# A change to a kernel

A Trainium2 kernel in raw Bass. Each change is traced through the code before it is run; then its result is given, and at the end why.

## The inputs

From the reference program:

~~~python
D_MODEL = 1024
BATCH = 1
SEQ = 512
DEPTH = 1
GRID_W = 64
CTX_LEN = 256
H_RET = 4
RET_DK = 128
RET_DV = 128
RET_W = H_RET * RET_DV
H_GDN = 4
GDN_DK = 128
GDN_DV = 128
GDN_W = H_GDN * GDN_DV
SHORT_CONV = 3
CHUNK = 128
ROPE_BASE = 10000.0
N_STATE = 2 * RET_W + 2 * GDN_W + 4 * H_GDN
N_QUERY = 2 * RET_W + 2 * GDN_W + 2 * D_MODEL
N_IN = N_STATE + N_QUERY
N_EXPERTS = 64
TOP_K = 8
N_GROUPS = 8
TOPK_GROUPS = 4
D_EXPERT = 256
D_SHARED = 256
ROUTED_SCALE = 2.5
EXPERT_BLOCK = 128
EPS = 1e-6
D_MIX = D_MODEL
CONV_CH = D_MIX // 2
CONV_WIDTH = 31
N_HEADS = 8
HEAD_DIM = (D_MIX - CONV_CH) // N_HEADS
ATTN_W = N_HEADS * HEAD_DIM
NA_ROWS = 8
NA_COLS = 16
QB_W = 16
KB_W = 32
N_EXPERTS_2 = 16
D_EXPERT_2 = 2048
EC_FACTOR = 2
N_MOD = 6
NEG_INF = -1e30
W_IN_COLS = 2 * CONV_CH + 3 * ATTN_W
_drawn_inputs = setup_inputs
def setup_inputs(seed=0):
    out = dict(first_inputs(seed))
    for name, value in second_inputs(seed + 1).items():
        if name != "x":
            out[name + "_2"] = value
    return out
def setup_inputs(seed=0):
    import zlib
    import numpy as np
    out = dict(_drawn_inputs(seed))
    spreads = {}
    factors = {'norm_mix_post': 3.65,
     'norm_ffn_post': 5.486,
     'ret_gn_w': 4.362,
     'gdn_norm_w': 4.1,
     'ctx_2': 3.268,
     'b_mod_2': 4.5,
     'norm_mix_g_2': 8.0,
     'conv_b_2': 8.0,
     'conv_ln_g_2': 8.0,
     'conv_ln_b_2': 8.0,
     'rpb_2': 8.0,
     'norm_ffn_g_2': 8.0}
    for name, (base, spread) in spreads.items():
        noise = np.random.default_rng([zlib.crc32(name.encode()), seed]).standard_normal(out[name].shape)
        drawn = base * np.exp(spread * noise) if base else spread * noise
        out[name] = jnp.asarray(drawn.astype(out[name].dtype))
    for name, factor in factors.items():
        out[name] = (out[name] * factor).astype(out[name].dtype)
    return out
~~~

## The kernel

This version passes the check below. Parts that the changes do not touch are left out, as marked.

~~~python
from contextlib import ExitStack
import concourse.bass as bass
import numpy as np
from concourse import mybir
ALU = mybir.AluOpType
ACT = mybir.ActivationFunctionType
F32 = mybir.dt.float32
I32 = mybir.dt.int32
U32 = mybir.dt.uint32
AX = mybir.AxisListType.X
EPS = 1e-6
NX, NC = 4, 2
# ... lines 13 to 51 left out
    cols, at = {}, 0
# ... lines 53 to 61 left out
def band_tables():
    band, row, column = [], [], []
    for b in (0, 1, 3):
# ... lines 65 to 67 left out
        row.append(kr[None, :] - qr[:, None] + 7)
        column.append(np.clip(kc[None, :] - qc[:, None] + 15, 0, 30))
    return np.stack(band), np.stack(row), np.stack(column)
# ... lines 71 to 78 left out
    def up(self, *step):
        self.n += self.unit
        assert self.total is None or self.n <= self.table[step], (step, self.n)
        if self.total is None:
            self.table[step] = self.n
        return self.sem, self.unit
    def at(self, *step):
        return self.sem, self.table[step] if self.total is not None else 0
# ... lines 87 to 105 left out
class Area:
    def __init__(self, arena, lo, hi):
        self.arena, self.at, self.hi = arena, lo, hi
    def __call__(self, n):
# ... lines 110 to 112 left out
        return self.arena[:, a:a + n]
# ... lines 114 to 121 left out
class Kernel:
    W = 53100
    def __init__(self, nc, ctx, I, out):
        self.nc, self.I, self.out = nc, I, out
        self.S = Signals(nc, ctx)
        self.arena = ctx.enter_context(nc.sbuf_tensor("arena", [128, self.W], F32))
        self.ps = [ctx.enter_context(nc.psum_tensor(f"b{i}", [128, 512], F32)) for i in range(8)]
        cst = Area(self.arena, 0, self.W)
# ... lines 130 to 135 left out
        self.R0 = cst.at
# ... lines 137 to 142 left out
        self.keep1 = ar.at
# ... lines 144 to 148 left out
        self.h2d = dram("h2d", [512, 1024], F32)
        self.h2d2 = self.h2d.rearrange("t (h d) -> (t h) d", h=2)
# ... lines 151 to 153 left out
    def area(self, lo, hi=None):
        return Area(self.arena, lo, hi or self.W)
# ... lines 156 to 159 left out
class Norm:
    def __init__(self, K, name, tiles, bufs, trash, ssc, dstT, banks, shared=True):
        self.shared = shared
        self.K, self.name, self.tiles, self.bufs, self.trash = K, name, tiles, bufs, trash
        self.ssc, self.dstT, self.banks = ssc, dstT, banks
        S = K.S
# ... lines 166 to 183 left out
    def shift(self, e, i):
        n, b = self.name, self.bufs[i % len(self.bufs)]
        e.wait_ge(*self.dve.at(n, "scaled", i))
        e.tensor_tensor(b, b, self.tiles[i][2], ALU.add).then_inc(*(self.pool if self.shared else self.dve).up(n, "row", i))
    def row(self, e, i):
        e.wait_ge(*(self.pool if self.shared else self.dve).at(self.name, "row", i))
    def transpose(self, e, i):
        n, nb, N = self.name, len(self.bufs), len(self.banks)
        self.row(e, i)
# ... lines 193 to 236 left out
    def done(self, e):
        self.out(e, len(self.tiles) - 1)
class Rows:
    def __init__(self, K, name, rows, gains, banks):
        self.K, self.name, self.rows, self.gains, self.banks = K, name, rows, gains, banks
        S = K.S
# ... lines 243 to 271 left out
    def done(self, e):
        for n, row in enumerate(self.rows):
            last = all((r[3] is None) != (row[3] is None) for r in self.rows[n + 1:])
            if last:
                e.wait_ge(*(self.act if row[3] is None else self.dve).at(self.name, n, 1))
def first_rows(K):
    S, C, I, ps, msb, HT = K.S, K.C, K.I, K.ps, K.msb, K.HT
    rows_at = K.area(K.R0, K.R0 + 4096)
    hb, trash = [rows_at(1024) for _ in range(3)], rows_at(1024)
    low, high = K.area(K.keep1, K.keep1 + 17716), K.area(K.keep1 + 27708)
# ... lines 282 to 289 left out
    K.first = dve
# ... lines 291 to 301 left out
    def act(e):
# ... lines 303 to 321 left out
        for g in (2, 3):
            r = slice(32 * g, 32 * g + 2)
            e.activation(msb[r, 0, :], ps[0][r, :], ACT.Copy).then_inc(*act_.up("row", g))
# ... lines 325 to 332 left out
    def dve_(e):
# ... lines 334 to 346 left out
        for g in (0, 1):
            r = slice(32 * g, 32 * g + 2)
            e.tensor_copy(msb[r, 0, :], ps[0][r, :]).then_inc(*dve.up("row", g))
# ... lines 350 to 359 left out
        for c, cols in enumerate((slice(0, 512), slice(512, 768))):
            for k in range(8):
                at = 2 * k + c
                e.tensor_scalar(HT[:, k, cols], HT[:, k, cols], scales[:, at:at + 1], mods[:, at:at + 1],
                                ALU.mult, ALU.add).then_inc(*dve.up("tokens", c, k))
    def pool(e):
        e.wait_ge(*dve.at("scales"))
    def pe(e):
# ... lines 368 to 384 left out
        for g in range(4):
            r = slice(32 * g, 32 * g + 2)
            e.wait_ge(*(dve if g < 2 else act_).at("row", g))
# ... lines 388 to 393 left out
def projections(K):
    S, C, I, ps, HT = K.S, K.C, K.I, K.ps, K.HT
    ar = K.area(K.keep1)
    K.FM = FM = ar(12 * 772).rearrange("p (b n) -> p b n", b=12)
    K.RK = RK = ar(3072).rearrange("p (t n) -> p t n", t=6)
    K.RV = RV = ar(3072).rearrange("p (t n) -> p t n", t=6)
    K.RQ = RQ = ar(2048).rearrange("p (t n) -> p t n", t=4)
    GABf = ar(96)
    K.GAB = GABf.rearrange("p (t n) -> p t n", t=6)
    K.keep2 = ar.at
# ... lines 404 to 410 left out
    K.lg, K.alog, K.dtb = lgs[:, 0:8], lgs[:, 8:16], lgs[:, 16:24]
# ... lines 412 to 414 left out
    K.proj_act, K.proj_dve, K.proj_pool, K.came_lg = act_, dve, pool_, came_lg
# ... lines 416 to 439 left out
    def pe(e):
        for i, (kind, ci, dst, where, _) in enumerate(groups):
            if i == 1:
                e.wait_ge(*K.first.at("tokens", 1, 7))
# ... lines 444 to 455 left out
            for k in range(8):
# ... lines 457 to 460 left out
                elif kind in "gvq":
                    f, lo, n = where
                    if i == 0:
                        e.wait_ge(*K.first.at("tokens", 0, k))
# ... lines 465 to 478 left out
    def act(e):
        e.wait_ge(*K.first.at("tokens", 1, 7))
# ... lines 481 to 488 left out
    def dve_(e):
        e.wait_ge(*K.first.at("tokens", 1, 7))
# ... lines 491 to 512 left out
    def pool(e):
        e.wait_ge(*K.first.at("tokens", 1, 7))
# ... lines 515 to 518 left out
    K.wrq, K.came_wrq = wr[0], came_w[0]
    K.rope_k = Rope(K, "k", RK)
    K.rope_q = Rope(K, "q", RQ)
    return pe, dve_, act, pool, sp
class Rope:
    def __init__(self, K, name, M):
        C, S = K.C, K.S
# ... lines 526 to 528 left out
        self.u = [K.arena[:, K.X0 + k * 1024:K.X0 + (k + 1) * 1024].rearrange("p (t h d) -> p t h d", t=4, h=4) for k in range(3)]
        h4 = M[:, 0:4, :].rearrange("p t (h z d) -> p t h z d", h=4, z=2)
        self.t1, self.t2 = h4[:, :, :, 0, :], h4[:, :, :, 1, :]
    def dve(self, e):
# ... lines 533 to 538 left out
        e.tensor_tensor(self.t2, self.t2, u[0], ALU.add).then_inc(*v.up(n, "done"))
# ... lines 540 to 546 left out
        S, I = K.S, K.I
        self.K, self.mring = K, mring
# ... lines 549 to 597 left out
def by_heads(K):
    S, FM, ps = K.S, K.FM, K.ps
    ar = K.area(K.keep2)
    ar(128), ar(36)
    K.KT = KT = ar(3072).rearrange("p (h n) -> p h n", h=4)
    K.QT = QT = ar(2048).rearrange("p (h n) -> p h n", h=4)
    K.KM = KM = ar(3072).rearrange("p (t n) -> p t n", t=6)
    K.VM = VM = ar(3072).rearrange("p (t n) -> p t n", t=6)
    K.keep3 = ar.at
    GQ = K.arena[:, K.R0:K.R0 + 2048].rearrange("p (t n) -> p t n", t=4)
# ... lines 608 to 611 left out
    K.heads_mm, K.heads_dve, K.heads_act, K.heads_pool = mm, dve, act_, pool_
# ... lines 613 to 689 left out
    def pool(e):
# ... lines 691 to 700 left out
        e.wait_ge(*K.rope_k.v.at("k", "done"))
# ... lines 702 to 706 left out
def all_of(e, *signals):
    for s in signals:
        e.wait_ge(*s.end())
def retention(K):
    S, C, ps = K.S, K.C, K.ps
    RK, RV, RQ, FM, GAB = K.RK, K.RV, K.RQ, K.FM, K.GAB
    lg, alog, dtb = K.lg, K.alog, K.dtb
    fa = K.area(K.keep1, K.keep1 + 3088)
# ... lines 715 to 722 left out
    K.keep4 = ar.at
    ra = K.area(K.R0, K.R0 + 4096)
    K.RO = RO = ra(2048).rearrange("p (t n) -> p t n", t=4)
    K.GO = ra(2048).rearrange("p (t n) -> p t n", t=4)
# ... lines 727 to 729 left out
    K.LA = LA = K.tiny(48).rearrange("p (t n) -> p t n", t=6)
    K.BE = BE = K.tiny(48).rearrange("p (t n) -> p t n", t=6)
# ... lines 732 to 735 left out
    K.ret = (mm, dve, act_, pool_)
# ... lines 737 to 753 left out
    def pe(e):
        all_of(e, K.heads_dve, K.heads_act)
        e.wait_ge(*K.rope_q.v.at("q", "done"))
# ... lines 757 to 785 left out
    def act(e):
        all_of(e, K.heads_mm, K.heads_dve, K.rope_q.v)
# ... lines 788 to 810 left out
    def dve_(e):
        all_of(e, K.heads_mm, K.heads_act)
# ... lines 813 to 815 left out
        e.tensor_tensor(DT, DT, per_col(C["up"], 4), ALU.mult).then_inc(*dve.up("dt", 0))
# ... lines 817 to 885 left out
def delta_rule(K):
    S, C, ps = K.S, K.C, K.ps
    KT, QT, KM, VM, LA, BE, GO = K.KT, K.QT, K.KM, K.VM, K.LA, K.BE, K.GO
    gw = K.area(K.keep1, K.keep2)
# ... lines 890 to 898 left out
    mring = [K.arena[:, K.keep4:K.keep4 + 1024], K.arena[:, K.keep4 + 1024:K.keep4 + 2048], gw(1024), gw(1024)]
    K.gate0 = K.arena[:, K.keep1 + 13824:K.keep1 + 17408], K.arena[:, K.keep4 + 2048:K.keep4 + 2560]
    K.came_gate0 = S.dma("wout0")
    assert K.keep1 + 17408 <= K.keep2
    rows = ModRows(K, mring, mres)
    mm, dve, act_, pool_ = S("gdn_mm"), S("gdn_dve"), S("gdn_act"), S("gdn_pool")
    K.gdn = (mm, dve, act_, pool_)
    K.modrows = rows
# ... lines 907 to 947 left out
    before = {x: order[i - 7] for i, x in enumerate(order) if i >= 7}
    def evacuated(e, x):
        n, u = x
        if u == "G":
            e.wait_ge(*dve.at(n, "rest"))
# ... lines 953 to 967 left out
    def pe(e):
        all_of(e, *K.ret)
# ... lines 970 to 1068 left out
    def act(e):
        all_of(e, *K.ret)
# ... lines 1071 to 1088 left out
    def act_large(e, n, ph):
        s, d, t = units[n]
        B = sets[n % 3]
        if ph == 0:
# ... lines 1093 to 1100 left out
            e.wait_ge(*dve.at(n, "rest"))
# ... lines 1102 to 1114 left out
    def dve_(e):
        all_of(e, *K.ret)
# ... lines 1117 to 1154 left out
    def dve_large(e, n, ph):
# ... lines 1156 to 1159 left out
        if ph == 0:
# ... lines 1161 to 1170 left out
            e.tensor_tensor(B["neg"][:, 0:4], heads(p[:, :])[:, :, endc], B["g"], ALU.subtract).then_inc(*dve.up(n, "rest"))
# ... lines 1172 to 1201 left out
                    e.tensor_copy(S_[d], p[:, :]).then_inc(*dve.up(n, "S"))
# ... lines 1203 to 1206 left out
                    e.tensor_tensor(S_[d], S_[d], p[:, :], ALU.add).then_inc(*dve.up(n, "S"))
    def pool(e):
        all_of(e, *K.ret)
# ... lines 1210 to 1243 left out
    def sp(e):
        all_of(e, *K.ret)
# ... lines 1246 to 1253 left out
def mixer_out(K):
    S, C, I, ps, HT, X = K.S, K.C, K.I, K.ps, K.HT, K.X
    RO, GO = K.RO, K.GO
    ar = K.area(K.keep1)
# ... lines 1258 to 1268 left out
    K.KFc = KFc = RYf[:, 0:1024].rearrange("p (b n) -> p b n", b=4)
    K.VTc = VTc = RYf[:, 1024:2048].rearrange("p (t n) -> p t n", t=2)
    K.A1x, K.S1x = GYf[:, 0:1024], GYf[:, 1024:2048]
    cbufs = [GT[:, i, 1024:2048] for i in range(2)]
    K.ss2 = ss2 = K.tiny(20)
    K.H2T = K.area(K.base1)(4096).rearrange("p (k n) -> p k n", k=8)
    r1, r2, r3 = K.tiny(16), K.tiny(16), K.tiny(16)
    K.ssm = ssm = K.tiny(12)
    RO3 = RO.rearrange("p t (h d) -> p (t h) d", h=4)
    GO3 = GO.rearrange("p t (h d) -> p (t h) d", h=4)
    q1 = K.arena[:, K.X0:K.X0 + 2048].rearrange("p (a d) -> p a d", a=16)
    q2 = K.arena[:, K.X0 + 2048:K.X0 + 4096].rearrange("p (a d) -> p a d", a=16)
    MT = K.area(K.keep1)(4096).rearrange("p (k n) -> p k n", k=8)
# ... lines 1282 to 1285 left out
    K.mix = (mm, dve, act_, pool_)
    K.came_rows = came_rows
# ... lines 1288 to 1295 left out
    norm = Norm(K, "ffn1", [(X[:, t, :], K.A2, K.S2, t * 128) for t in range(4)],
                [GZf[:, 0:1024], GZf[:, 1024:2048], RGf[:, 1024:2048], RGf[:, 0:1024]], RGf[:, 0:1024],
                ssm[:, 4:8], K.H2T, (0, 1, 2, 3, 6, 7, 4, 5))
    K.norm2, K.rows_first2 = norm, rows2
    came_cx, came_gain2, K.came_h2 = S.dma("cx2"), S.dma("gains2"), S.dma("h2rows")
    kept = K.came_h2
# ... lines 1302 to 1315 left out
    def sp(e):
        all_of(e, *K.gdn)
        all_of(e, K.modrows.mm, K.modrows.dve)
# ... lines 1319 to 1339 left out
        rows.done(e)
        all_of(e, K.modrows.out)
        e.dma_start(K.msb, K.modd).then_inc(*came_rows.up())
        for t in range(4):
# ... lines 1344 to 1346 left out
            e.wait_ge(*norm.pool.at("ffn1", "row", t))
            e.dma_start(K.h2d[t * 128:(t + 1) * 128, :], norm.bufs[t]).then_inc(*kept.up(t))
    def pe(e):
        all_of(e, *K.gdn[1:])
# ... lines 1351 to 1394 left out
        rows.done(e)
# ... lines 1396 to 1448 left out
    def act(e):
        all_of(e, *K.gdn)
        for n in range(6):
            if n == 2:
                all_of(e, K.modrows.out)
# ... lines 1454 to 1511 left out
    def dve_(e):
        all_of(e, *K.gdn)
# ... lines 1514 to 1556 left out
        rows.done(e)
# ... lines 1558 to 1583 left out
    def pool(e):
        all_of(e, *K.gdn)
# ... lines 1586 to 1604 left out
def experts(K):
    S, C, I, ps = K.S, K.C, K.I, K.ps
    H2T = K.H2T
    hi = K.area(K.base1 + 4096, K.keep1)
    XG = [hi(512) for _ in range(4)]
    ar = K.area(K.keep1)
# ... lines 1611 to 1615 left out
    K.after_ring = ar.at
# ... lines 1617 to 1621 left out
    rows = K.area(K.R0, K.R0 + 3072)
# ... lines 1623 to 1643 left out
    rest = [y.rearrange("(p r) d -> p r d", p=128) for y in K.yd[1:]]
# ... lines 1645 to 1681 left out
    def sp(e):
        e.wait_ge(*K.mix[0].at("k", 3))
        K.rows_first2.done(e)
# ... lines 1685 to 1687 left out
        K.norm2.done(e)
        all_of(e, K.came_h2, *K.mix)
        e.wait_ge(*dve.at("clear"))
        for i, y in enumerate(rest):
# ... lines 1692 to 1708 left out
    def pe(e):
        K.norm2.done(e)
# ... lines 1711 to 1816 left out
    def tokens_T(e, i):
# ... lines 1818 to 1821 left out
        if i == 1:
            e.wait_ge(*dve.at("slots"))
# ... lines 1824 to 1827 left out
    def act(e):
        K.norm2.done(e)
# ... lines 1830 to 1843 left out
        e.wait_ge(*dve.at("slots"))
# ... lines 1845 to 1870 left out
        up = XGT[n % 2].rearrange("p c n -> p (c n)")[:, 0:256].rearrange("p (j f) -> p j f", j=2)
# ... lines 1872 to 1883 left out
    def top8(e):
# ... lines 1885 to 1908 left out
        e.tensor_scalar(KP, KP, 4.0, None, ALU.is_lt).then_inc(*dve.up("kept"))
        e.wait_ge(*dve.now())
        e.tensor_scalar(KQ, KP, 1e30, -1e30, ALU.mult, ALU.add).then_inc(*dve.up("kept", 1))
# ... lines 1912 to 1939 left out
    def place(e):
# ... lines 1941 to 2012 left out
        e.scalar_tensor_tensor(out=GI.bitcast(I32), in0=ps[7][:, 0:160], scalar=C["below"], in1=E0, op0=ALU.add, op1=ALU.add).then_inc(*dve.up("slots"))
    def dve_(e):
        K.norm2.done(e)
        all_of(e, K.mix[0])
# ... lines 2017 to 2042 left out
    def pool(e):
        K.norm2.done(e)
        all_of(e, K.came_h2)
# ... lines 2046 to 2051 left out
        e.wait_ge(*dve.at("slots"))
        all_of(e, *began, zeroed)
# ... lines 2054 to 2076 left out
    def more(e):
        all_of(e, came_ov)
# ... lines 2079 to 2100 left out
    def ov_first(e):
        if isinstance(e, Count):
            return
        all_of(e, came_ov)
# ... lines 2105 to 2108 left out
        e.indirect_dma_start(xr, None, K.h2d2, off(gcol.bitcast(U32)), bounds_check=1023, oob_is_err=False).then_inc(o["xg"], 16)
# ... lines 2110 to 2168 left out
    K.moe = (mm, dve, act_, pool_, *yout)
    return pe, dve_, act, pool, sp
def combine(K):
    S, ps, X = K.S, K.ps, K.X
    at = K.area(K.keep1 + 8192)
    late = K.area(K.keep1 + 28672)
# ... lines 2175 to 2182 left out
    K.norm3, K.comb = norm_x, dve
    def sp(e):
        all_of(e, *K.moe)
# ... lines 2186 to 2242 left out
def projections2(K):
    S, I, ps, HT = K.S, K.I, K.ps, K.HT
    ar = K.area(K.keep1 + 2048)
    fm = lambda n: ar(4 * n).rearrange("p (b n) -> p b n", b=4)
    K.QF, K.KF = QF, KF = fm(512), fm(512)
    K.VT = VT = ar(2048).rearrange("p (t n) -> p t n", t=4)
    K.VC, K.CY, K.YCT, K.YAT = VC, CY, YCT, YAT = fm(542), fm(512), fm(512), fm(512)
    ar(128)
    table_at = {6: ar.at, 7: ar.at + 768, 4: K.keep1 + 12536, 5: K.keep1 + 13304}
# ... lines 2252 to 2256 left out
    K.keep5 = ar.at
    table_at.update({h: K.keep5 + 8192 + 768 * h for h in range(4)})
    none_at = K.keep5 + 11776
    none = K.arena[:, none_at:none_at + 256]
    whole = lambda h: K.arena[:, table_at[h]:table_at[h] + 768]
    def bias(h, v):
        a = table_at[h] + 256 * v
        m = (none_at - a) // 256
        return K.arena[:, a:none_at + 256].rearrange("p (a n) -> p a n", n=256)[:, 0:m + 1:m, :]
    K.bias = bias
    K.lnc = lnc = K.tiny(8)
    K.VP = [VT[:, g, :] for g in range(4)] + [gain[:, 0:512], gain[:, 512:1024], K.arena[:, K.keep5 + 11264:K.keep5 + 11776]]
    came_r, came_m = [S.dma(f"rpb{i}") for i in range(4)], S.dma("gnw")
    pairs = K.tiny(7).bitcast(I32)
    came_pairs, kept_v, K.came_vp = S.dma("convw"), S.dma("wrt"), S.dma("xg0")
    wr = [ar(4096), ar(4096), K.area(K.keep1 + 12504)(4096)]
    came_cw, K.came_ln, came_gain = S.dma("convw2"), S.dma("lnr"), S.dma("gains2")
    came_w = [S.dma("win2_0"), S.dma("win2_1"), S.dma("win2_2")]
    mm, dve, act_, pool_ = S("proj2_mm"), S("proj2_dve"), S("proj2_act"), S("proj2_pool")
    K.proj2 = (mm, dve, act_, pool_)
    norm = K.norm3
    K.rows_b2 = rows = Rows(K, "block2b", [(K.G1, 2, "selx", None, 0.0), (K.S2, 3, "selx", None, 0.0), (K.G2, 5, "selx", None, 0.0),
                                           (K.A2, 4, "selx", 0, 1.0)], gain.rearrange("p (n d) -> p n d", n=1), range(4, 8))
# ... lines 2280 to 2286 left out
    def sp(e):
        for ci in range(5):
            if ci == 2:
                norm.done(e)
# ... lines 2291 to 2294 left out
            if ci == 2:
# ... lines 2296 to 2298 left out
                for h in (0, 1, 2, 3, 6, 7):
                    e.dma_start(whole(h), I["rpb_2"][h]).then_inc(*came_r[h % 4].up(h))
# ... lines 2301 to 2305 left out
        for h in (4, 5):
            e.dma_start(whole(h), I["rpb_2"][h]).then_inc(*came_r[h % 4].up(h))
    def pe(e):
        for i in range(len(groups) - 1):
# ... lines 2310 to 2312 left out
            if i == 2:
                norm.transpose(e, 2)
                norm.transpose(e, 3)
                norm.done(e)
# ... lines 2317 to 2326 left out
            if 12 <= i < 16:
                rows.done(e)
# ... lines 2329 to 2344 left out
    K.proj2_last, K.proj2_out = last_part, lambda e, kind, f: e.wait_ge(*act_.at("out", number[kind, f]))
    def act(e):
        norm.done(e)
# ... lines 2348 to 2366 left out
    K.proj2_out_last = lambda e: out(e, len(groups) - 1)
    def masked(e, h):
        e.wait_ge(*came_r[h % 4].at(h + 4 if h in (2, 3) else h))
        e.scalar_tensor_tensor(out=whole(h), in0=whole(h), scalar=-1.0, in1=mask, op0=ALU.mult,
# ... lines 2371 to 2376 left out
    def dve_(e):
        norm.done(e)
# ... lines 2379 to 2399 left out
    K.conv_done = lambda e: e.wait_ge(*dve.at("tap", 3, 30))
    def pool(e):
        norm.done(e)
# ... lines 2403 to 2407 left out
        rows.done(e)
# ... lines 2409 to 2415 left out
def attention(K):
    S, I, ps = K.S, K.I, K.ps
# ... lines 2418 to 2422 left out
    K.wo = wo = [at_(4096).rearrange("p (k n) -> p k n", k=8) for _ in range(2)]
# ... lines 2424 to 2429 left out
    K.came_wo = came_wo = [S.dma("wo2_0"), S.dma("wo2_1")]
    mm, dve, act_ = S("att_mm"), S("att_dve"), S("att_act")
    proj_dve = K.proj2[1]
    K.att = (mm, dve, act_)
# ... lines 2434 to 2437 left out
    def sp(e):
        all_of(e, K.proj2[0])
        e.dma_start(wo[0], I["w_out_2"][0]).then_inc(*came_wo[0].up())
        e.wait_ge(*dve.at("low", 7, 1))
        e.dma_start(wo[1], I["w_out_2"][1]).then_inc(*came_wo[1].up())
    def pool(e):
        pass
    def pe(e):
        K.conv_done(e)
        for t in range(4):
            K.proj2_out(e, "q", t)
            for b in range(4):
                x = e.transpose(ps[4 + t][:, hs(b)], CY[:, b, hs(t)], K.ident)
            x.then_inc(*mm.up("ym", t))
        K.proj2_last(e, range(0, 4))
        K.proj2_out(e, "k", 0)
        for n in range(2):
            e.wait_ge(*act_.at("ym", 2 * n + 1))
            scores(e, n)
        K.proj2_last(e, range(4, 8))
        for n in range(N):
            if n + 2 < N:
                scores(e, n + 2)
            if n == N - 1:
                back(e)
            spread(e, n)
            if n:
                values(e, n - 1)
        values(e, N - 1)
    def scores(e, n):
        c, b = tile_of(n)
        at_k = 64 * BANDS[b]
        if n >= 2:
            e.wait_ge(*dve.at("low", n - 2, 1))
        if n % 4 == 0 and c:
            K.proj2_out(e, "k", c)
        for i in range(2):
            r = slice(64 * i, 64 * i + 64)
            e.matmul(score(n, i)[:, 0:256], QF[r, c, hs(b)], KF[r, c, at_k:at_k + 256], start=True, stop=False, skip_group_check=True)
        for i in range(2):
            r = slice(64 * i, 64 * i + 64)
            x = e.matmul(score(n, i)[:, 256:512], QF[r, c, hs(b)], KFc[r, c, :], start=False, stop=True, skip_group_check=True)
        x.then_inc(*mm.up("scores", n))
    def spread(e, n):
        e.wait_ge(*dve.at("p", n, 1))
        if n == 0:
            K.proj2_out(e, "k", 1)
        else:
            taken(e, n - 1)
        for i in range(2):
            for k in range(4):
                x = e.transpose(ps[i][:, hs(k)], SB[n % 3][:, i, hs(k)], K.ident)
            x.then_inc(*mm.up("spread", n, i))
    def taken(e, n):
        if n < N - 1:
            e.wait_ge(*act_.at("pt", n, 0))
        else:
            e.wait_ge(*dve.at("pt", n, 0))
        e.wait_ge(*dve.at("pt", n, 1))
    def values(e, n):
        c, b = tile_of(n)
        taken(e, n)
        if n == 0:
            e.wait_ge(*K.came_vp.at("pair", 6))
            K.proj2_out(e, "k", 3)
        if b == 0 and c >= 2:
            e.wait_ge(*act_.at("ya", c - 2))
        for k in range(4):
            for i in range(2):
                h = 2 * c + i
                v = VP[BANDS[b] + 2 * k] if k < 2 else VTc[:, k - 2, :]
                x = e.matmul(ps[2 + c % 2][64 * i:64 * i + 64, hs(b)], v[:, h * 64:(h + 1) * 64], PT[n % 2][:, i, k, :],
                             start=(k == 0), stop=(k == 3), skip_group_check=True)
        x.then_inc(*mm.up("values", n))
    def back(e):
        e.wait_ge(*dve.at("normed", 3))
        e.wait_ge(*dve.at("low", N - 1, 1))
        for b in range(4):
            for t in range(4):
                x = e.transpose(ps[4 + (b + 1) % 4][:, hs(t)], YM[:, t, hs(b)], K.ident)
            x.then_inc(*mm.up("back", b))
    def act(e):
# ... lines 2520 to 2527 stand in the diff
                e.activation(p, p, ACT.Exp, bias=low[:, 2 * n + i:2 * n + i + 1], scale=-1.0,
                             accum_out=z_[:, 2 * n + i:2 * n + i + 1]).then_inc(*act_.up("exp", n, i))
            if n:
                take(e, n - 1)
            if 2 <= n < 6:
                t = n - 2
                e.wait_ge(*dve.at("mean"))
                e.wait_ge(*act_.now())
                e.activation(trash, YM[:, t, :], ACT.Square, bias=m4[:, t:t + 1], accum_out=v4[:, t:t + 1]).then_inc(*act_.up("sq", t))
            if n == 6:
                e.wait_ge(*act_.at("sq", 3))
                e.activation(v4, v4, ACT.Sqrt, bias=K.eps, scale=1.0 / 512).then_inc(*act_.up("std"))
            if n >= 5 and n % 4 == 1:
                ya(e, (n - 5) // 4)
        e.wait_ge(*K.came_ln.at())
        for b in range(4):
            e.wait_ge(*mm.at("back", b))
            e.activation(YCT[:, b, :], ps[4 + (b + 1) % 4][:, :], ACT.Silu, bias=K.lnc[:, 4 + b:5 + b],
                         scale=K.lnc[:, b:b + 1]).then_inc(*act_.up("yc", b))
        ya(e, 3)
    def take(e, n):
        e.wait_ge(*mm.at("spread", n, 0))
        if n >= 2:
            e.wait_ge(*mm.at("values", n - 2))
        e.activation(PT[n % 2][:, 0, :, :], heads(ps[0][:, :]), ACT.Copy).then_inc(*act_.up("pt", n, 0))
    def ya(e, c):
        if c == 0:
            e.wait_ge(*act_.at("sq", 3))
        e.wait_ge(*mm.at("values", 4 * c + 3))
        e.activation(YAT[:, c, :].rearrange("p (r g c) -> p g r c", r=8, g=8),
                     ps[2 + c % 2][:, :].rearrange("p (g r c) -> p g r c", r=8, g=8), ACT.Copy).then_inc(*act_.up("ya", c))
    def dve_(e):
        for n in range(N + 1):
            if n < N:
                lowest(e, n)
            if n:
                divided(e, n - 1)
            if n >= 2:
                spread_out(e, n - 2, 1)
            if n == 0:
                e.wait_ge(*act_.at("ym", 3))
                e.tensor_scalar(m4, m4, -1.0 / 512, None, ALU.mult).then_inc(*dve.up("mean"))
            if n == 7:
                e.wait_ge(*act_.at("std"))
                e.reciprocal(v4, v4).then_inc(*dve.up("rstd"))
            if 8 <= n < 12:
                t = n - 8
                e.wait_ge(*dve.at("rstd"))
                e.tensor_scalar(YM[:, t, :], YM[:, t, :], m4[:, t:t + 1], v4[:, t:t + 1], ALU.add, ALU.mult).then_inc(*dve.up("normed", t))
        for i in range(2):
            spread_out(e, N - 1, i)
    def lowest(e, n):
        c, b = tile_of(n)
        e.wait_ge(*mm.at("scores", n))
        if n == 0:
            e.wait_ge(*K.proj2[3].at("none"))
            e.wait_ge(*mm.at("ym", 3))
        if n >= 3:
            e.wait_ge(*mm.at("spread", n - 3, 1))
        for i in range(2):
            h = 2 * c + i
            if b == 0:
                e.wait_ge(*proj_dve.at("table", h))
            e.tensor_tensor_reduce(out=halves(SB[n % 3][:, i, :]), in0=halves(score(n, i)[:, :]), in1=K.bias(h, KINDS[b]),
                                   scale=1.0, scalar=3.0e38, op0=ALU.add, op1=ALU.min,
                                   accum_out=low[:, 2 * n + i:2 * n + i + 1]).then_inc(*dve.up("low", n, i))
    def divided(e, n):
        z = z_[:, 2 * n:2 * n + 2]
        e.wait_ge(*act_.at("exp", n, 1))
        e.reciprocal(z, z).then_inc(*dve.up("z", n))
        e.wait_ge(*dve.at("z", n))
        for i in range(2):
            p = SB[n % 3][:, i, :]
            e.tensor_scalar(p, p, z[:, i:i + 1], None, ALU.mult).then_inc(*dve.up("p", n, i))
    def spread_out(e, n, i):
        e.wait_ge(*mm.at("spread", n, i))
        if n >= 2:
            e.wait_ge(*mm.at("values", n - 2))
        e.tensor_copy(PT[n % 2][:, i, :, :], heads(ps[i][:, :])).then_inc(*dve.up("pt", n, i))
    return pe, dve_, act, pool, sp
def mixer_out2(K):
    S, ps, X = K.S, K.ps, K.X
    YAT, YCT, wo = K.YAT, K.YCT, K.wo
    lsc = K.CY.rearrange("p b n -> p (b n)")
    otmp = [lsc[:, 0:512], lsc[:, 512:1024]]
# ... lines 2613 to 2619 stand in the diff
    mm, dve, act_ = S("out2_mm"), S("out2_dve"), S("out2_act")
    route_mm = S("ec_mm")
    K.mix2 = (mm, dve, act_)
    K.norm_f = norm = Norm(K, "ffn2", [(X[:, t, :], K.A2, K.S2, t * 128) for t in range(4)], K.H2, lsc[:, 1024:2048],
                           K.ss2[:, 8:12], H2T, range(4))
    groups = [("o", t, c) for t in range(4) for c in range(2)]
    def bank(g):
        return 5 + (2 * g[1] + g[2]) % 3
    def pe(e):
        for i, g in enumerate(groups):
            p = ps[bank(g)]
            if i >= 3:
                e.wait_ge(*dve.at(*groups[i - 3]))
            _, t, c = g
            if t == 0:
                e.wait_ge(*K.came_wo[c].at())
            if i == 0:
                e.wait_ge(*K.att[2].at("yc", 3))
            for k in range(4):
                e.matmul(p[:, :], YCT[:, k, hs(t)], wo[c][:, k, :], start=(k == 0), stop=False)
            if i == 0:
                e.wait_ge(*K.att[2].at("ya", 3))
            for k in range(4):
                x = e.matmul(p[:, :], YAT[:, k, hs(t)], wo[c][:, 4 + k, :], start=False, stop=(k == 3))
            x.then_inc(*mm.up(*g))
            if g[1]:
                if g[2]:
                    norm.transpose(e, g[1] - 1)
                elif g[1] > 1:
                    route(e, g[1] - 2)
        route(e, 2)
        norm.transpose(e, 3)
        route(e, 3)
    def route(e, t):
        norm.out(e, t)
        if t == 0:
            e.wait_ge(*K.came_wr2.at())
        for k in range(8):
            x = e.matmul(ps[4][:, t * 16:t * 16 + 16], H2T[:, k, hs(t)], wrt[:, k, :], start=(k == 0), stop=(k == 7))
        x.then_inc(*route_mm.up("route", t))
    def act(e):
        all_of(e, *K.att)
        for t in range(4):
            e.wait_ge(*dve.at("x", t, 1))
            norm.square(e, t)
            if t:
                norm.out_act(e, t - 1)
        norm.out_act(e, 3)
    def dve_(e):
        all_of(e, *K.att)
        K.rows_b2.done(e)
        for g in groups:
            _, t, c = g
            cs = slice(c * 512, (c + 1) * 512)
            e.wait_ge(*mm.at(*g))
            e.tensor_tensor(otmp[c], ps[bank(g)][:, :], K.G1[:, cs], ALU.mult).then_inc(*dve.up(*g))
            e.wait_ge(*dve.now())
            e.tensor_tensor(X[:, t, cs], X[:, t, cs], otmp[c], ALU.add).then_inc(*dve.up("x", t, c))
            if c:
                norm.scale(e, t)
                if t:
                    norm.out_dve(e, t - 1)
        norm.out_dve(e, 3)
    def pool(e):
        all_of(e, *K.att)
        norm.shifts(e)
    def nothing(e):
        pass
    return pe, dve_, act, pool, nothing
def experts2(K):
    S, C, I, ps, X = K.S, K.C, K.I, K.ps, K.X
    early = K.area(K.base1)
    slots = [early(4096) for _ in range(4)]
    ar = K.area(early.at)
    assert K.H2b is not None and early.at == K.keep1 + 10240
    HID = ar(1024).rearrange("p (c n) -> p c n", c=2)
    SIL = ar(1024).rearrange("p (c n) -> p c n", c=2)
    HT2 = [ar(1024).rearrange("p (c n) -> p c n", c=8) for _ in range(2)]
    Y2 = [ar(512) for _ in range(2)]
    ST = [ar(512) for _ in range(2)]
    assert ar.at <= K.keep1 + 16504
    ar = K.area(K.after2)
    XG, XSf = ar(1024), ar(1024)
    XS = XSf.rearrange("p (k n) -> p k n", k=8)
    msbf = K.msb.rearrange("p b n -> p (b n)")
    gfin, tokens = msbf[:, 512:1536], msbf[:, 0:512]
    used = Area(K.arena, 128, NCONST)
    in_consts = used(2048)
    G2h = used(512)
# ... lines 2709 to 2717 stand in the diff
    m4, v4 = K.tiny(4), K.tiny(4)
    spare = [K.tiny(1), K.tiny(1)]
    AE = SIL[0:16, 0, :]
    ss2 = K.ss2
    came_gf, kept = S.dma("late2"), S.dma("h2rows2")
    came = [S.dma(f"ring{i}") for i in range(NR)]
    came_xg = [S.dma("xs0"), S.dma("xs1")]
    sent = S.dma("out")
    mm, dve, act_, pool_ = S("ec_mm"), S("ec_dve"), S("ec_act"), S("ec_pool")
    norm = K.norm_f
    pieces = []
    for n in range(17):
        if n < 16:
            pieces += [(kind, n, q) for q in range(3 if n == 15 else 4) for kind in "gu"]
        if n > 0:
            pieces += [("d", n - 1, q) for q in range(4)]
        if n == 15:
            pieces[-2:-2] = [("g", 15, 3), ("u", 15, 3)]
    pieces[-1:] = [("d", 15, 3, i) for i in range(2)]
    at = {u: i for i, u in enumerate(pieces)}
    source = {"g": I["w_gate_2"], "u": I["w_up_2"], "d": I["w_down_2"]}
    sums = [ps[4]] * 15 + [ps[0]]
    free_banks = (6, 7, 2, 3, 1, 4, 5)
    late = [(n, t, hf) for n in (14, 15) for t in range(4) for hf in range(2)]
    back_to = {(n, t, hf): ps[6 + hf] for n in range(14) for t in range(4) for hf in range(2)}
    back_to.update({g: ps[free_banks[i % 7]] for i, g in enumerate(late)})
    reused = {g: late[i - 7] for i, g in enumerate(late) if i >= 7}
# ... lines 2745 to 2762 stand in the diff
                e.wait_ge(*pool_.at("g2h", 1))
            if i == 8:
                e.wait_ge(*mm.at("route", 3))
            if i >= NR:
                e.wait_ge(*mm.at("piece", pieces[i - NR]))
            weight, place = source[kind][n, q], i % NR
            if part:
# ... lines 2770 to 2775 stand in the diff
        for t in range(4):
            e.wait_ge(*dve.at("final", t))
            e.dma_start(K.out[0, t * 128:(t + 1) * 128, :], X[:, t, :]).then_inc(*sent.up(t))
        for s in S.by.values():
            if s.total:
                e.wait_ge(*s.end())
    def weights(e, u):
        i = at[u]
        e.wait_ge(*came[i % NR].at("w", i))
        return slots[i % NR]
    def pe(e):
        opened(e)
        e.wait_ge(*dve.at("aff"))
        for t in range(4):
            x = e.transpose(ps[5][0:16, hs(t)], AF[:, t, :], K.ident)
        x.then_inc(*mm.up("affT"))
        e.wait_ge(*dve.at("indices"))
        eye = K.ident[0:16, 0:16].rearrange("p (q o) -> p o q", o=2)
        for o in range(2):
            r = slice(64 * o, 64 * o + 64)
            e.matmul(ps[6][r, 0:16], IXf, K.ident[0:16, 0:16], start=True, stop=True, skip_group_check=True)
            e.matmul(ps[6][r, 16:32], TOPV, K.ident[0:16, 0:16], start=True, stop=True, skip_group_check=True)
            x = e.matmul(ps[6][r, 32:40], IXf, eye[:, o, :], start=True, stop=True, skip_group_check=True)
        x.then_inc(*mm.up("columns"))
        e.wait_ge(*dve.at("columns"))
        tokens_T(e, 0)
        for n in range(17):
            if n < 16:
                gate_up(e, n, range(3 if n == 15 else 4))
            if 0 < n < 15:
                down(e, n - 1, range(4))
            if n == 15:
                down(e, 14, (0, 1))
                gate_up(e, 15, (3,))
                down(e, 14, (2, 3))
            if n < 16:
                for c in range(2):
                    if c:
                        e.wait_ge(*dve.at("hidT", n, 0))
                    elif n:
                        e.wait_ge(*dve.at("hidT", n - 1, 1))
                    e.wait_ge(*dve.at("hid", n, 1))
                    for j in range(4):
                        x = e.transpose(ps[5][:, hs(j)], HID[:, c, hs(j)], K.ident)
                    x.then_inc(*mm.up("hidT", n, c))
            if 0 < n < 15:
                back(e, n - 1)
            if n % 2 and n < 15:
                tokens_T(e, (n + 1) // 2)
        down(e, 15, (0,))
        back(e, 14)
        down(e, 15, (1, 2, 3))
        back(e, 15)
    def tokens_T(e, q):
        e.wait_ge(*came_xg[q % 2].at(q))
        for half in range(2):
            if q:
                e.wait_ge(*dve.at("add", 2 * q - 2, 3, half))
            for j in range(4):
                x = e.transpose(ps[6 + half][:, hs(j)], XG[:, hs(half * 4 + j)], K.ident)
            x.then_inc(*mm.up("tokens", q, half))
    def gate_up(e, n, twos):
        q = n // 2
        e.wait_ge(*act_.at("tokens", q))
        e.wait_ge(*dve.at("tokens", q))
        for two in twos:
            for kind, b in (("g", 0), ("u", 2)):
                w = weights(e, (kind, n, two))
                if two == 0 and n:
                    e.wait_ge(*dve.at("hid", n - 1, 1))
                for kb in (2 * two, 2 * two + 1):
                    for u in range(4):
                        c, hf = u // 2, u % 2
                        x = e.matmul(ps[b + c][64 * hf:64 * hf + 64, :], XS[:, kb, (n % 2) * 64:(n % 2) * 64 + 64],
                                     w[kb % 2][:, u * 512:u * 512 + 512], start=(kb == 0), stop=(kb == 7), skip_group_check=True)
                x.then_inc(*mm.up("piece", (kind, n, two)))
    def down(e, n, qs):
        H, p = HT2[n % 2], sums[n]
        e.wait_ge(*dve.at("hidT", n, 1))
        if 0 < n < 15:
# ... lines 2856 to 2866 left out
    def back(e, n):
        e.wait_ge(*dve.at("st", n))
        e.wait_ge(*dve.at("y", n))
        for t in range(4):
            for hf in range(2):
# ... lines 2872 to 2879 left out
                elif n:
                    e.wait_ge(*dve.at("add", n - 1, 3, hf))
                    if n % 2 == 1:
                        e.wait_ge(*(dve if hf else act_).at("tokens", n // 2))
                else:
                    e.wait_ge(*(dve if hf else act_).at("tokens", 0))
                r = slice(64 * hf, 64 * hf + 64)
                e.matmul(back_to[n, t, hf][:, :], ST[n % 2][r, hs(t)], Y2[n % 2][r, :], start=True, stop=True).then_inc(*mm.up("back", n, t, hf))
    def act(e):
        opened(e)
# ... lines 2890 to 2909 left out
    def tokens_act(e, q):
        if q:
            e.wait_ge(*mm.at("piece", ("u", 2 * q - 1, 3)))
        e.wait_ge(*mm.at("tokens", q, 0))
        e.activation(XS[:, 0:4, :], heads(ps[6][:, :]), ACT.Copy).then_inc(*act_.up("tokens", q))
    def tokens_dve(e, q):
        if q:
            e.wait_ge(*mm.at("piece", ("u", 2 * q - 1, 3)))
        e.wait_ge(*mm.at("tokens", q, 1))
        e.tensor_copy(XS[:, 4:8, :], heads(ps[7][:, :])).then_inc(*dve.up("tokens", q))
    def dve_(e):
        opened(e)
# ... lines 2922 to 2947 left out
        e.wait_ge(*came_gf.end())
# ... lines 2949 to 2966 left out
                        e.tensor_tensor(o, o, back_to[q, t, hf][:, :], ALU.add).then_inc(*dve.up("add", q, t, hf))
# ... lines 2968 to 2980 left out
    def weighted(e, q):
# ... lines 2982 to 2985 left out
        e.tensor_scalar(ST[q % 2], tokens, ID16[:, q:q + 1], W16[:, q:q + 1], ALU.is_equal, ALU.mult).then_inc(*dve.up("st", q))
        e.wait_ge(*mm.at("piece", [u for u in pieces if u[:2] == ("d", q)][-1]))
        e.tensor_tensor(Y2[q % 2], sums[q][:, :], G2h, ALU.mult).then_inc(*dve.up("y", q))
    def final(e, t):
# ... lines 2990 to 2993 left out
        e.wait_ge(*came_gf.end())
        e.scalar_tensor_tensor(out=X[:, t, :], in0=X[:, t, :], scalar=r, in1=gfin, op0=ALU.mult, op1=ALU.mult).then_inc(*dve.up("final", t))
    def pool(e):
        opened(e)
        e.wait_ge(*norm.pool.at("ffn2", "row", 3))
# ... lines 2999 to 3002 left out
        all_of(e, kept)
        e.wait_ge(*dve.at("pairs"))
        for q in range(8):
            if q:
                e.wait_ge(*mm.at("tokens", q - 1, 1))
            e.indirect_dma_start(XG, None, K.h2d, off(IDP.bitcast(U32)[:, q:q + 1])).then_inc(*came_xg[q % 2].up(q))
# ... lines 3009 to 3012 left out
        K = Kernel(nc, ctx, I, out)
# ... lines 3014 to 3040 left out
def layouts(i):
# ... lines 3042 to 3061 left out
    at = [0, 512, 1024, 1536, 2064, 3088, 2576, 3600, 4112, 4624, 5136, 5648]
# ... lines 3063 to 3092 left out
    A["tokens_2"] = np.broadcast_to(np.arange(512, dtype=np.float32), (128, 512))
    A["gfin_2"] = rows(f("norm_final_g_2")).reshape(128, 1024)
# ... lines 3095 to 3099 left out
    band, row, column = band_tables()
    A["rpb_2"] = f("rpb_2")[0][:, row, column].transpose(0, 2, 1, 3).reshape(8, 128, 768)
# ... lines 3102 to 3120 left out
~~~

## The check

Each version is built for the chip and then run in the instruction-level simulator with its race detector on. The run must end, and the outputs must be finite and agree with the reference within bounds. A version can fail by a data race, a semaphore race, a deadlock, NaN or inf, wrong values, a read of memory that it has not written, or a refusal by the build. The simulator fills memory that was never written with NaN and refuses most reads of bytes that still belong to an earlier tile.

## Change 1, to the kernel above

~~~diff
--- before.py
+++ after.py
@@ -2520,8 +2520,9 @@
         for t in range(4):
             e.wait_ge(*mm.at("ym", t))
             e.activation(YM[:, t, :], ps[4 + t][:, :], ACT.Copy, accum_out=m4[:, t:t + 1]).then_inc(*act_.up("ym", t))
-        K.proj2_out_last(e)
         for n in range(N):
+            if n == 2:
+                K.proj2_out_last(e)
             for i in range(2):
                 p = SB[n % 3][:, i, :]
                 e.wait_ge(*dve.at("low", n, i))
@@ -2613,7 +2614,7 @@
     under = K.area(K.keep1 + 16504)
     K.H2Tf, K.H2a, K.wrt2 = under(4096), under(2048), under(128)
     K.after2 = under.at
-    K.H2b = K.arena[:, K.keep1 + 8192:K.keep1 + 10240]
+    K.H2b = K.arena[:, K.keep1 + 10240:K.keep1 + 12288]
     K.H2 = [K.H2a[:, 0:1024], K.H2a[:, 1024:2048], K.H2b[:, 0:1024], K.H2b[:, 1024:2048]]
     H2T, wrt = K.H2Tf.rearrange("p (k n) -> p k n", k=8), K.wrt2.rearrange("p (k n) -> p k n", k=8)
     K.came_wr2 = S.dma("wrt2")
@@ -2709,9 +2710,8 @@
     AF, EXf = (used(64).rearrange("p (t n) -> p t n", t=4) for _ in range(2))
     TOPV, IXr, IXf = used(64)[0:16, :], used(64)[0:16, :], used(64)[0:16, :]
     ID16, W16, IDP = used(16), used(16), used(8)
-    one, two, three, held = slots
     late4, rest, rest2 = ar(4096), ar(2048), ar(2048)
-    whole = [one, two, three, late4, None, held, None, K.arena[:, K.R0:K.R0 + 4096], K.H2Tf]
+    whole = [*slots, None, late4, None, K.arena[:, K.R0:K.R0 + 4096], K.H2Tf]
     slots = [x is not None and (x[:, 0:2048], x[:, 2048:4096]) for x in whole]
     slots[4], slots[6] = (in_consts, rest), (K.H2a, rest2)
     NR = len(slots)
@@ -2745,18 +2745,18 @@
     def opened(e):
         all_of(e, *K.mix2)
         K.rows_b2.done(e)
+    def rows_out(e):
+        opened(e)
+        for t in range(4):
+            e.wait_ge(*norm.pool.at("ffn2", "row", t))
+            e.dma_start(K.h2d[t * 128:(t + 1) * 128, :], K.H2[t]).then_inc(*kept.up(t))
+        e.dma_start(tokens, I["tokens_2"]).then_inc(*came_gf.up("tokens"))
+        e.dma_start(gfin, I["gfin_2"]).then_inc(*came_gf.up("gfin"))
     def sp(e):
         all_of(e, *K.att)
         e.dma_start(K.wrt2, I["w_rt_2"].rearrange("p k n -> p (k n)")).then_inc(*K.came_wr2.up())
         for i, (kind, n, q, *part) in enumerate(pieces):
-            if i == 3:
-                opened(e)
-                e.dma_start(tokens, I["tokens_2"]).then_inc(*came_gf.up("tokens"))
-                e.dma_start(gfin, I["gfin_2"]).then_inc(*came_gf.up("gfin"))
-            if i == 5:
-                for t in range(4):
-                    e.wait_ge(*norm.pool.at("ffn2", "row", t))
-                    e.dma_start(K.h2d[t * 128:(t + 1) * 128, :], K.H2[t]).then_inc(*kept.up(t))
+            if i == 6:
                 all_of(e, kept)
                 norm.done(e)
             if i == 7:
@@ -2770,6 +2770,8 @@
                 e.dma_start(slots[place][part[0]], weight[:, part[0] * 2048:part[0] * 2048 + 2048]).then_inc(*came[place].up("w", i))
             elif whole[place] is None:
                 e.dma_start(slots[place][0], weight[:, 0:2048]).then_inc(*came[place].up("half", i))
+                if i == 4:
+                    rows_out(e)
                 e.dma_start(slots[place][1], weight[:, 2048:4096]).then_inc(*came[place].up("w", i))
             else:
                 e.dma_start(whole[place], weight).then_inc(*came[place].up("w", i))
~~~

### Trace

1. Hunks in order.
 - Attention `act`: `K.proj2_out_last(e)` moves from before the loop to `n == 2`. It touches the ACT order, the last projection bank and its "out" step.
 - `mixer_out2`: `K.H2b` moves from keep1+8192..10240 to keep1+10240..12288. It backs `K.H2[2]` and `K.H2[3]`.
 - `experts2` slots: `whole` becomes slots 0-3, None, late4, None, R0, H2Tf.
 - `sp`: the row stores, `tokens` and `gfin` move into `rows_out`, called at i == 4 between the two halves. The `opened` call at i == 3 goes, and `kept`/`norm.done` are waited at i == 6.

2. ACT move: can it close a cycle? The relevant waits are `spread(0)` on `K.proj2_out(e, "k", 1)` and `values(0)` on `K.proj2_out(e, "k", 3)`. ACT at n = 0 does exp 0. At n = 1 it does exp 1 and `take(e, 0)`, which needs `mm.at("spread", 0, 0)`. Only then comes n = 2 and the last evacuation. On PE, trip 0 is scores(2), spread(0). Trip 1 is scores(3), spread(1), values(0). If the last group is ("k", 3), values(0) is the first to need it. ACT reaches it after needing spread(0) only, so no cycle exists. If it were another group that scores(0) or spread(0) needs, it would hang. The group list is left out, so this stays a small residue. The bank order (spread into `ps[0]`, `ps[1]` behind k 1, values into `ps[2]` behind k 3) points to k 3 as the late one.

3. Where does the new `H2b` lie? `projections2` takes `ar = K.area(K.keep1 + 2048)`.
 - `QF` 2048..4096, `KF` 4096..6144, `VT` 6144..8192.
 - `VC = fm(542)` is 4*542 = 2168 columns: 8192..10360.
 - `CY` 10360..12408, `YCT` 12408..14456, `YAT` 14456..16504.
 The end 16504 equals `under = K.area(K.keep1 + 16504)` and the assertion in `experts2`, which confirms the sum. The old `H2b`, 8192..10240, lay wholly in `VC`. The new one, 10240..12288, takes the last 120 columns of `VC` and 1928 columns of `CY`.

4. Is `CY` dead in `mixer_out2`? It is not: `lsc = K.CY.rearrange("p b n -> p (b n)")` and `otmp = [lsc[:, 0:512], lsc[:, 512:1024]]`, with `lsc[:, 1024:2048]` as the norm's trash. So `otmp[0]` is 10360..10872, `otmp[1]` 10872..11384, and trash 11384..12408. `H2[2]` is 10240..11264: it shares 512 columns with `otmp[0]` and 392 with `otmp[1]`. `H2[3]` is 11264..12288: it shares 120 columns with `otmp[1]` and 904 with trash.

5. DVE by hand. For t = 0 and t = 1, `norm.scale` writes `H2[0]` and `H2[1]` in `H2a`, which is apart from `otmp`. For t = 2, c = 1, after the x add, `norm.scale(e, 2)` writes `H2[2]`, the buffer that `shift` reads as `self.bufs[i % len(self.bufs)]`. Then `norm.out_dve(e, 1)` runs. For t = 3, c = 0, DVE waits `mm.at("o", 3, 0)` and writes `otmp[0]`, columns 120..632 of `H2[2]`. For c = 1 it writes `otmp[1]`, columns 632..1024 of `H2[2]`.

6. Who else holds `H2[2]` then? Pool runs `shift(2)`: after "scaled" 2 it does `e.tensor_tensor(b, b, self.tiles[i][2], ALU.add)`, reading and writing all 1024 columns. Does the DVE write at t = 3 wait for it? `mm.at("o", 3, 0)` comes from PE, whose order is: group (2,1), `norm.transpose(e, 1)`, group (3,0), `route(e, 1)`, group (3,1), `norm.transpose(e, 2)`. Before group (3,0), PE has waited only for row 1 through `transpose(1)`; row 2 is waited after group (3,1). `out_dve(e, 1)` concerns tile 1. Therefore nothing printed orders Pool's shift of `H2[2]` against DVE's `otmp[0]` write.

7. The same bytes have later readers. PE's `norm.transpose(e, 2)` reads `H2[2]` after row 2, again with no order against the `otmp` writes of t = 3 after (3,1) fires. SP's row store to `K.h2d` follows them, so it would store products in place of normalised rows. The values are thus damaged as well as racing. The engines are independent streams joined only by semaphores, as the Trainium skill's page "Trainium Architecture — The Big Picture" states.

8. Trash against `H2[3]`: ACT's `square(3)` writes trash before the statistic that `scale(3)` needs. `otmp[1]` at t = 3 is read by the x add before the scale; the scale's internal waits are left out. This pair looks ordered and adds no certain fault.

9. `AE = SIL[0:16, 0, :]` starts at keep1+11264, the first 512 columns of `H2[3]`. Its writer follows `mm.up("affT")`. The SP store of `H2[3]` completes on `kept`, printed as waited only by SP and Pool. The AE writer's waits are left out; a second overlap is possible here. `HID` at 10240 is written after gathered tokens, which Pool issues after `all_of(e, kept)`, so that one closes.

10. SP slots. Slot 3 is 6144..10240, over `VT` and `VC`; `all_of(e, *K.att)` covers their attention readers, and the old reason for holding it back (`H2b`) is gone. At i = 4, `in_consts` is now written before `opened`. Its constants' readers within `mixer_out2` are not visible, so no fault can be claimed. The second half, `rest`, follows `rows_out`. i = 5 goes to late4; i = 6 targets `K.H2a` after `kept` and `norm.done`, which closes the reuse of `H2[0]` and `H2[1]`. The list still has nine entries, and no new semaphore cycle shows, as `rows_out` waits only on `mixer_out2`.

11. The certain finding is steps 4 to 6: moved `H2[2]` lies over `otmp`, and Pool's shift of tile 2 is unordered with DVE's `otmp[0]` write for t = 3. The race detector should report that before wrong values are compared. The ACT move's hang is only a remote possibility. The forecast is a data race.

Verdict before the run: it fails with a data race (chance of passing: 4 in 100).

### Result

The version failed with a data race.

~~~text
RaceCondition: Single-core race (core 0)
WRITE(arena) without proper synchronization with prior op WRITE(arena) which is Pool instruction #369, but this WRITE is only synchronized with Pool instructions through #368.
Prior Instruction I-17696 :  PL TensorTensor wait:S[norm_dve]>=37 out=[dt.float32@arena_set+30217:[[53100, 128], [1, 1024]]] in=[dt.float32@arena_set+30217:[[53100, 128], [1, 1024]], dt.float32@arena_set+9225:[[53100, 128], [1, 1024]]] op=AluOpType.add  update:S[norm_pool]++1
Current Instruction I-13715 : DVE TensorTensor wait:S[out2_mm]>=7 out=[dt.float32@arena_set+30337:[[53100, 128], [1, 512]]] in=[dt.float32@b5_set:[[512, 128], [1, 512]], dt.float32@arena_set+7177:[[53100, 128], [1, 512]]] op=AluOpType.mult  update:S[out2_dve]++1
~~~

## Trying a fix

Steps 4 to 6 found it. Pool instruction #369 is the shift of `H2[2]`, column 30217 (keep1+10240); DVE's write at 30337 (keep1+10360) is `otmp[0]`, reading bank b5 after `out2_mm` 7, group (3, 0). The scratch must leave; step 9's `AE` over `H2[3]`, likely racing the row store, moves too.

~~~diff
--- before.py
+++ after.py
@@ -2610,6 +2610,6 @@
     S, ps, X = K.S, K.ps, K.X
     YAT, YCT, wo = K.YAT, K.YCT, K.wo
-    lsc = K.CY.rearrange("p b n -> p (b n)")
-    otmp = [lsc[:, 0:512], lsc[:, 512:1024]]
+    lsc = K.msb.rearrange("p b n -> p (b n)")
+    otmp = [lsc[:, 512:1024], lsc[:, 1024:1536]]
     under = K.area(K.keep1 + 16504)
     K.H2Tf, K.H2a, K.wrt2 = under(4096), under(2048), under(128)
@@ -2622,5 +2622,5 @@
     route_mm = S("ec_mm")
     K.mix2 = (mm, dve, act_)
-    K.norm_f = norm = Norm(K, "ffn2", [(X[:, t, :], K.A2, K.S2, t * 128) for t in range(4)], K.H2, lsc[:, 1024:2048],
+    K.norm_f = norm = Norm(K, "ffn2", [(X[:, t, :], K.A2, K.S2, t * 128) for t in range(4)], K.H2, K.H2[3],
                            K.ss2[:, 8:12], H2T, range(4))
     groups = [("o", t, c) for t in range(4) for c in range(2)]
@@ -2718,5 +2718,5 @@
     m4, v4 = K.tiny(4), K.tiny(4)
     spare = [K.tiny(1), K.tiny(1)]
-    AE = SIL[0:16, 0, :]
+    AE = Y2[1][0:16, :]
     ss2 = K.ss2
     came_gf, kept = S.dma("late2"), S.dma("h2rows2")
~~~

The 1024 product columns move to `msb`, whose modulation rows are spent once `K.att` and `rows_b2` end and which SP refills only after `opened`. The trash shares `H2[3]`, as "ffn1" shares its fourth buffer; the last square precedes that tile's scale. `AE` takes `Y2[1]`, idle until expert 1. No space is added. The remaining risk is a left-out reader of `msb`, of `Y2[1]`, or of the constants loaded earlier at `i == 4`; it is moderate. Chance of passing: 77 in 100.

The patched version passed the check.

The run confirms that the reported race is gone; the patched version was not run on a chip. It cures the fault with disjoint bytes and no added wait: `otmp` lies in `msb`, and `H2b`, the slot order and `rows_out` stay as the change set them. It gives up the separate trash: the squares now write into `H2[3]`. The `AE` move rests on left-out lines, was marked likely, and no run tested it alone.

## Why change 1 failed

The rule: a new writer of a buffer's bytes must be ordered, directly or through other engines, after every earlier use of them. Of Pool's rows, a wait on PE's group (3,0) carries only what PE itself had waited for, up to row 1. Row 2 comes into PE's order only after group (3,1).

In the kernel before the change, `H2b` at keep1+8192..10240 lay in `VC`, outside `CY`, so no wait between the shift and the products was needed.

A chip would be harmed (not run): the engines are independent, by the Trainium skill's architecture page. By the code, DVE overwrites the scaled row whatever Pool's timing, and SP stores it only after `opened(e)`.

The trace in hindsight. The forecast was right. Steps 4 to 6 decided it, and they hold.

Step 6 took `out_dve(e, 1)` to concern tile 1 although its body is left out; the message, which finds DVE synchronized with Pool only up to the instruction before the shift of tile 2, fits this. Step 2 guessed that the last group is ("k", 3). The ACT move remains in the patched version, which passed, so the simulator shows no deadlock from it.

Step 9's possible second overlap, `AE` within `H2[3]`, is absent from the patched version, where `AE` lies in `Y2[1]`. Whether it raced was not run. Step 10's doubt about the early load of `in_consts` is answered as far as the check goes: the patched version keeps that load and passed. Step 10 is inexact where it says that `rows_out` waits only on `mixer_out2`: `opened` also calls `K.rows_b2.done(e)`, for rows made in `projections2`. DVE in `mixer_out2` makes the same wait, so this adds no cycle.

To carry over. When a buffer is moved into memory thought dead, list every view of the new range, scratch aliases such as `otmp` included. Then check that each later write there is ordered, directly or through other engines, after every earlier use of the buffer, for every tile in flight.
